# A change to a kernel

A Trainium2 kernel in raw Bass. Each change is traced through the code before it is run; then its result is given, and at the end why.

## The inputs

From the reference program:

~~~python
D_MODEL = 1024
BATCH = 1
SEQ = 512
DEPTH = 1
DEC_BATCH = 1
DEC_SEQ = 32
PAST_LEN = 256
CHUNK = 64
N_META = 16
ROPE_THETA = 500000.0
EPS = 1e-6
QBLOCK = 128
A_HEADS = 8
A_NOPE = 64
A_ROPE = 32
A_V = 64
A_QRANK = 256
A_KVRANK = 128
A_SCALE = (A_NOPE + A_ROPE) ** -0.5
B_HEADS = 8
B_HEAD_DIM = 64
B_ROT = B_HEAD_DIM // 4
B_SCALE = B_HEAD_DIM ** -0.5
IDX_HEADS = 8
IDX_DIM = 64
IDX_ROT = IDX_DIM // 4
IDX_TOPK = 256
IDX_W_SCALE = (IDX_HEADS * IDX_DIM) ** -0.5
PEER_HEADS = 8
PEER_DKEY = 128
N_KEYS = 128
N_EXPERTS = N_KEYS * N_KEYS
PEER_TOPK = 16
PEER_BLOCK = 256
IN_SPLITS = (A_QRANK, A_KVRANK, A_ROPE, B_HEADS * B_HEAD_DIM, B_HEAD_DIM, B_HEAD_DIM,
             IDX_HEADS * IDX_DIM, IDX_HEADS, IDX_DIM, D_MODEL, D_MODEL)
IN_COLS = A_QRANK + A_KVRANK + A_ROPE + B_HEADS * B_HEAD_DIM + 2 * B_HEAD_DIM + IDX_HEADS * IDX_DIM + IDX_HEADS + IDX_DIM + 2 * D_MODEL
kernel_name = 'hybrid_mla_dsa_peer_stream_step'
~~~

The reference program's inputs, by name, type and shape:

~~~text
x_prompt: float32 [1, 512, 1024]
x_sample: float32 [1, 32, 1024]
cache_a_latent: float32 [1, 1, 256, 128]
cache_a_kpe: float32 [1, 1, 256, 32]
cache_b_k: float32 [1, 1, 256, 64]
cache_b_v: float32 [1, 1, 256, 64]
cache_b_idx_k: float32 [1, 1, 256, 64]
meta_tokens: float32 [16, 1024]
ln1_g: float32 [1, 1024]
w_in: float32 [1, 1024, 3688]
a_q_norm_g: float32 [1, 256]
a_kv_norm_g: float32 [1, 128]
a_w_uq: float32 [1, 256, 768]
a_w_ukv: float32 [1, 128, 1024]
a_qk_g: float32 [1, 2, 96]
b_qk_g: float32 [1, 2, 64]
w_o_a: float32 [1, 512, 1024]
w_o_b: float32 [1, 512, 1024]
w_out: float32 [1, 1024, 1024]
ln2_g: float32 [1, 1024]
peer_wq: float32 [1, 1024, 1024]
peer_subkeys: float32 [1, 8, 2, 128, 64]
peer_u: float32 [1, 16384, 1024]
peer_v: float32 [1, 16384, 1024]
~~~

## The kernel

This version passes the check below. Parts that the changes do not touch are left out, as marked.

~~~python
import numpy as np
import concourse.bass as bass
from concourse import mybir
F32 = mybir.dt.float32
F32R = mybir.dt.float32r
BF16 = mybir.dt.bfloat16
U32 = mybir.dt.uint32
ALU = mybir.AluOpType
ACT = mybir.ActivationFunctionType
AX_X = mybir.AxisListType.X
P = 128
D = 1024
DC = D // P
SEQ, DEC, META, PAST = 512, 32, 16, 256
TOK = SEQ + DEC + META
NQ = SEQ + DEC
NT = 5
# ... lines 18 to 24 left out
H = 8
NOPE, ROPE, AV = 64, 32, 64
AQK = NOPE + ROPE
QRANK, KVRANK = 256, 128
HD = 64
BROT = HD // 4
A_SCALE = AQK ** -0.5
B_SCALE = HD ** -0.5
# ... lines 33 to 37 left out
C_B = C_KPE + ROPE
NPAIR = H + 1
C_BV = C_B + NPAIR * 2 * HD
C_IW = C_BV + HD
COLS = C_IW + H
PJ = COLS // 4
assert PJ * 4 == COLS and PJ <= 512
NKEY = 128
PH = 8
TOPE = 16
SLOTS = PH * TOPE
HALF = NQ // 2
HIDE = -1e30
NEG = -3.0e38
# ... lines 52 to 57 stand in the diff
G_KN = G_Q + AQK
TABS = 2 * ROPE + 2 * BROT
# ... lines 60 to 75 left out
        self.nc, self.at = nc, at
# ... lines 77 to 94 left out
def project(nc, io, m, sem):
    pl = Plan(nc, m.free)
# ... lines 97 to 104 left out
    gains = pl("gains", [P, GAINS])
    tabs = pl("tabs", [P, NT, TABS])
# ... lines 107 to 109 left out
    pl = Plan(nc, m.ring + 2 * 4 * H * DEC)
# ... lines 111 to 114 left out
    ln1, qg = m.ln1, m.qg
# ... lines 116 to 120 left out
    ident = m.ident
# ... lines 122 to 130 left out
    with psum("ps_x", [P, DC, P]) as ps_x, psum("ps_pj", [P, 2, 512]) as ps_pj, \
            psum("ps_tr", [P, 2, 4, P]) as ps_tr, psum("ps_mm", [P, 2, 512]) as ps_mm, nc.Block() as block:
        s_x = [sem(f"a_x{n}") for n in range(2)]
# ... lines 134 to 142 left out
        s_xs = sem("a_xs")
# ... lines 144 to 176 left out
        earlier = {4: 5, 0: 6}
# ... lines 178 to 182 left out
        def _(sp):
            sp.dma_start(x2[0][0:DEC, :], io.x_sample[:, :]).then_inc(s_x[0], 16)
            sp.dma_start(x2[0][DEC:DEC + META, :], io.meta_tokens[:, :]).then_inc(s_x[0], 16)
            sp.dma_start(latc[:, :], io.lat_t[:, :]).then_inc(s_early, 16)
            sp.dma_start(w_ukv[:, :], io.w_ukv[:, :]).then_inc(s_early, 16)
            sp.dma_start(x2[1][:, :], io.x_prompt[0:P, :]).then_inc(s_x[1], 16)
            sp.dma_start(ln1[:, :], io.ln1[:, :]).then_inc(s_ln, 16)
# ... lines 190 to 195 stand in the diff
            for c in range(2, 4):
                sp.dma_start(w_tok[:, c, :, :], io.w_tok[c, :, :, :]).then_inc(s_win[c], 16)
# ... lines 198 to 217 left out
        def _(pool):
            nc.gpsimd.memset(ident[:, :], 0.0).then_inc(s_ident, 1)
# ... lines 220 to 224 left out
        def _(act):
            act.dma_start(m.bik_at(KCACHE, PAST)[0:HD], io.bk_t[:, :]).then_inc(s_cache, 16)
            act.dma_start(m.bik_at(KCACHE, PAST)[HD:P], io.ik_t[:, :]).then_inc(s_cache, 16)
# ... lines 228 to 244 left out
            def tr_out(key):
# ... lines 246 to 248 left out
                bank = ps_tr[:, n % 2, :, :]
# ... lines 250 to 291 left out
            def root_rows(t):
                lo = 0 if t < NT else 16
# ... lines 294 to 333 left out
        def _(dve):
# ... lines 335 to 340 left out
            def x_scale(t):
                r, n = rows_of(t), nth[t]
                dve.wait_ge(s_x[n], 16 if t < 4 else 32)
                x, st = x2[n], stx[:, n, :]
                step(v.tensor_tensor_reduce(out=xs[0:r, :], in0=x[0:r, :], in1=x[0:r, :], scale=1.0, scalar=0.0,
                                            op0=ALU.mult, op1=ALU.add, accum_out=st[0:r, 0:1]), s_step)
                v.tensor_scalar(st[:, 1:2], st[:, 0:1], 1.0 / D, EPS, ALU.mult, ALU.add).then_inc(s_ms_x, 1)
                dve.wait_ge(s_rt_x, n + 1)
                step(v.reciprocal(st[:, 3:4], st[:, 2:3]), s_step)
                step(v.tensor_scalar(x[0:r, :], x[0:r, :], st[0:r, 3:4], None, ALU.mult), s_xs)
# ... lines 351 to 366 left out
            def latent_norm(t):
# ... lines 368 to 386 left out
                tab = tabs[0:r, t, :]
                step(rotate(buf[:, C_KPE:C_B].unsqueeze(1), tab[:, 0:ROPE], tab[:, ROPE:2 * ROPE], 1, ROPE // 2),
                     s_step)
            def head_norm(t):
# ... lines 391 to 409 left out
                tab = tabs[0:r, t, :]
                heads = buf[:, C_B:C_BV].rearrange("p (n k) -> p n k", n=2 * NPAIR)
                step(rotate(heads[:, :, 0:BROT], tab[:, 2 * ROPE:2 * ROPE + BROT],
                            tab[:, 2 * ROPE + BROT:TABS], 2 * NPAIR, BROT // 2), s_norm)
            def qk_norm(t):
# ... lines 415 to 417 left out
                lo = 0 if new else 16
# ... lines 419 to 446 left out
                if new:
                    tab = tabs[0:r, t, :]
# ... lines 449 to 464 left out
        def _(pe):
# ... lines 466 to 574 left out
GROUP = 32
GROUPS = P // GROUP
SG = SLOTS // GROUPS
PH2 = PH // GROUPS
# ... lines 579 to 586 left out
QD = D // GROUPS
WRING = 4
UNITS = 3 * H
# ... lines 590 to 602 stand in the diff
TANH = float(np.sqrt(2.0 / np.pi))
def first_block(i):
    return BLOCKS.index((i, 0))
def blocks_of(i):
    return [n for n, b in enumerate(BLOCKS) if b[0] == i]
def blocks_through(p):
    return sum(b[0] <= PASSES[p][-1] for b in BLOCKS)
# ... lines 610 to 615 left out
        self.res = self.out + 4
# ... lines 617 to 628 left out
def places(nc, m):
    pl = Plan(nc, m.mid)
# ... lines 631 to 652 left out
    m.xb = [pl(f"xb{i}", [P, D]) for i in range(2)]
    m.hrows = [pl(f"hrows{i}", [P, D]) for i in range(2)]
    m.st = pl("st", [P, 2, 4])
    m.px = pl("px", [P, 4])
    m.pst = pl("pst", [P, 3, NSUMS])
    m.inv_n = pl("invn", [P, NSUMS])
    m.wch = [pl(f"wch{i}", [P, D]) for i in range(WRING)]
# ... lines 660 to 688 left out
    first = Plan(nc, m.ring)
# ... lines 690 to 696 left out
    first = Plan(nc, m.late)
    m.qh0 = first("qh0", [P, PH, DEC])
    m.sc0 = first("sc0", [P, 1, PH2, 2, NKEY])
    m.wide_h = first("wideh", [P, DC, P + 2 * DEC])
# ... lines 701 to 707 stand in the diff
    oab, qh, score = m.oab, m.qh, m.score
    rel, logit, prob = ([x[:, a, :] for a in range(2)] for x in (m.rel, m.logit, m.prob))
    prob_t = [m.prob_t[:, a, :, :] for a in range(2)]
    ln1, qg, px, pst, inv_n = m.ln1, m.qg, m.px, m.pst, m.inv_n
    pr = m.sg[:, :, :, :].rearrange("p a j k -> p (a j k)")[:, 0:COLS]
    pairs = pr[:, C_B:C_BV].rearrange("p (n k) -> p n k", n=NPAIR)
    xin = m.qh[:, :, :].rearrange("p h k -> p (h k)")
    junk = m.oab[:, :, :].rearrange("p x c -> p (x c)")
# ... lines 716 to 721 left out
    gains = m.prob_t[:, :, :, :].rearrange("p a j k -> p (a j k)")[:, 0:GAINS]
    tab = m.prob_t[:, :, :, :].rearrange("p a j k -> p (a j k)")[:, GAINS:GAINS + TABS]
    early, early_t, best, mx, total, inv, sg, part = m.early, m.early_t, m.best, m.mx, m.total, m.inv, m.sg, m.part
    xb, hrows, st, wch, sc, work, cand, top, val = m.xb, m.hrows, m.st, m.wch, m.sc, m.work, m.cand, m.top, m.val
# ... lines 726 to 737 left out
    few_small = few_a[:, 6 * FEW:6 * FEW + 32]
    few_iw, few_mx = few_small[:, 0:2], few_small[:, 2:10].rearrange("p (n k) -> p n k", n=4)
# ... lines 740 to 746 stand in the diff
        return sc if i else sc0
    def at_of(i):
        return slice(0, P) if i else slice(P, P + DEC)
# ... lines 750 to 758 left out
        return sum(queries(i) for i in PASSES[p])
# ... lines 760 to 797 left out
    def few_valued():
        return ps_v[:, 0:4 * AV].rearrange("p (n d) -> p n d", n=4)
# ... lines 800 to 814 stand in the diff
    U_AT, V_AT = J_AT + 13, J_AT + 15
    loads = [(p, j) for p in range(NP)
             for j in (list(range(J_AT, V_AT + 1)) + list(range(CHUNKS)) if p else range(2 * SOON, K_AT))]
    place = {x: n for n, x in enumerate(loads)}
    def slot_of(p, j):
        return place[(p, j)] % WRING
    def loads_of(p, j):
# ... lines 822 to 828 stand in the diff
        n = 6 if p else 8
        j, r = divmod(k, n)
# ... lines 831 to 838 left out
    with psum("ps_h", [P, D]) as ps_h, psum("ps_v", [P, QD]) as ps_v, \
# ... lines 840 to 847 stand in the diff
        s_xt = sem("s_xt")
        s_ht = sem("s_ht")
# ... lines 850 to 867 left out
        s_x = [sem(f"s_x{a}") for a in range(2)]
        s_wl = [sem(f"s_wl{i}") for i in range(WRING)]
        s_wu = [sem(f"s_wu{i}") for i in range(WRING)]
# ... lines 871 to 896 left out
        s_av = sem("s_av")
# ... lines 898 to 907 left out
        s_xs = sem("s_xs")
# ... lines 909 to 915 stand in the diff
        s_rep = sem("s_rep")
# ... lines 917 to 931 left out
        def _(sp):
# ... lines 933 to 942 stand in the diff
            def load_gate(p, n):
                j, a = divmod(n, 2)
                load(p, G_AT + n, io.w_gate[DC * a + j, :, :, :].rearrange("p c k -> p (c k)"))
            def load_x(i):
                t = tile(i)
                if i >= 2:
                    sp.wait_ge(s_xc, first_block(i - 1))
                if t < 4:
                    sp.dma_start(xb[i % 2][:, :], io.x_prompt[P * t:P * (t + 1), :]).then_inc(s_x[i % 2], 16)
                else:
                    sp.dma_start(xb[i % 2][0:DEC, :], io.x_sample[:, :]).then_inc(s_x[i % 2], 16)
            for p, members in enumerate(PASSES):
# ... lines 955 to 967 stand in the diff
                    for n in range(WRING):
                        load_gate(p, n)
# ... lines 970 to 995 stand in the diff
        @block.gpsimd
        def _(pool):
# ... lines 998 to 1001 left out
            for h in range(H):
                here, cols = slice(META * h, META * (h + 1)), slice(AV * h, AV * (h + 1))
                pool.dma_start(vm[here, 0, cols], m.va_of(4)[DEC:DEC + META, h, :]).then_inc(s_vm, 16)
                pool.dma_start(vm[here, 1, cols], m.vb_of(4)[DEC:DEC + META, :]).then_inc(s_vm, 16)
            for c in range(NCOL):
# ... lines 1007 to 1009 left out
                elif k == 0:
# ... lines 1011 to 1017 stand in the diff
                pool.indirect_dma_start(rows[c % RING][:, :, :].rearrange("p a d -> p (a d)"), None,
                                        io.peer_uv[:, :], at).then_inc(s_uv[c % RING], 16)
        @block.tensor
        def _(pe):
            def turn_x(i):
                pe.wait_ge(s_xsn, i - 1)
                pe.wait_ge(s_sc, first_block(i) + 1)
# ... lines 1025 to 1028 left out
            def projection(p, i, c, n):
                if n == 0:
                    pe.wait_ge(s_ht, 2 * (i - 1))
                    if c >= 2:
                        pe.wait_ge(s_prq, 4 * (i - 2) + c - 1)
                for j in (4 * c + 2 * n, 4 * c + 2 * n + 1) if c < 3 else (12,):
                    cols, deep = (512, 2) if c < 3 else (COLS - 3 * 512, DC)
                    w = use(p, J_AT + j)[:, 0:cols * deep].rearrange("p (c k) -> p c k", c=deep)
                    for b in range(deep):
                        k = 2 * (j % 4) + b
# ... lines 1039 to 1044 stand in the diff
                    ins = nc.tensor.transpose(ps_f[:, 4, P * j:P * (j + 1)], src, ident[:, :])
                ins.then_inc(s_lt, 1)
            def up(p, i):
                pe.wait_ge(s_ltc, i - 1)
                pe.wait_ge(s_prq, 4 * (i - 1))
                w = [use(p, U_AT + k) for k in range(2)]
                for j in range(2):
                    for k in range(2):
                        ins = nc.tensor.matmul(ps_f[:, 2 + j, 0:4 * AQK], cq[:, k, :], w[k][:, 4 * AQK * j:4 * AQK * (j + 1)],
# ... lines 1054 to 1059 stand in the diff
                ins.then_inc(s_wu[slot_of(p, V_AT)], 1)
            def turn_pairs(i):
# ... lines 1062 to 1068 left out
            def turn_heads(i):
                pe.wait_ge(s_qk, i - 1)
                for bank, src, g in ((3, qf, 0), (4, qf, 1), (0, kf, 0), (1, kf, 1)):
                    if bank < 2:
                        pe.wait_ge(s_pairc, 3 * (i - 2) + bank + 1)
# ... lines 1074 to 1076 left out
            def scores(i, u):
# ... lines 1078 to 1083 left out
                if u >= back:
                    before, _ = unit(u - back)
# ... lines 1086 to 1172 left out
            def few_values(n):
                pe.wait_ge(s_fptc, n + 1)
                for j, (c, r, row) in enumerate(few_chunks):
                    first, final = j == 0, j == len(few_chunks) - 1
# ... lines 1177 to 1199 left out
            def use(p, j):
                pe.wait_ge(s_wl[slot_of(p, j)], 16 * loads_of(p, j))
                return wch[slot_of(p, j)]
            def gate(p, j, a):
# ... lines 1204 to 1211 left out
                ins.then_inc(s_wu[slot_of(p, G_AT + 2 * j + a)], 1)
            def blend(p, j):
                n = width_of(p)
                if j == 0:
                    pe.wait_ge(s_otc, 2 * (PASSES[p][-1] + 1))
# ... lines 1217 to 1225 left out
                ins.then_inc(s_wu[slot_of(p, Z_AT + j)], 1)
            def out(p, k):
# ... lines 1228 to 1238 left out
                ins.then_inc(s_wu[slot_of(p, O_AT + k)], 1)
            def turn_rows(i):
                q = queries(i)
                pe.wait_ge(s_xs, i + 1)
# ... lines 1243 to 1247 left out
            def ask(p, n):
                x = width_of(p)
                if n == 0:
                    pe.wait_ge(s_h2, 2 * (PASSES[p][-1] + 1))
                if n >= 2:
                    pe.wait_ge(s_qc, PH * p + n - 1)
                w = use(p, Q_AT + n)[:, :].rearrange("p (c k) -> p c k", c=DC)
                for k in range(DC):
                    ins = nc.tensor.matmul(ps_f[:, 2 + n % 2, 0:x], w[:, k, :], h_of(p)[:, k, 0:x],
                                           start=(k == 0), stop=(k == DC - 1))
# ... lines 1258 to 1277 stand in the diff
                    w = (k - lag) // U
# ... lines 1279 to 1290 stand in the diff
                            up(p, i)
                        if x == 23:
# ... lines 1293 to 1321 left out
                    if k == at.turn:
                        turn_out(members[-1])
                    if at.mix <= k < at.mix + DC:
                        blend(p, k - at.mix)
# ... lines 1326 to 1331 stand in the diff
                    if at.ask <= k < at.ask + PH:
                        ask(p, k - at.ask)
                        if p == 0 and k == at.ask + GROUPS:
# ... lines 1335 to 1341 left out
            def spread(n):
                i, g = BLOCKS[n]
                here = slice(GROUP * g, GROUP * (g + 1))
# ... lines 1345 to 1387 left out
        def _(act):
            def root_x(i):
                act.wait_ge(s_msx, i - 1)
                nc.scalar.activation(px[:, 2:3], px[:, 1:2], ACT.Sqrt).then_inc(s_rtx, 1)
            def projected(p, i, c):
                if c == 0:
                    act.wait_ge(s_mt, DC * p)
                last_w = J_AT + min(4 * c + 3, 12)
# ... lines 1396 to 1401 stand in the diff
            def latents_out(i):
                act.wait_ge(s_lt, i - 1)
                for j in range(2):
                    nc.scalar.activation(cq[:, j, :], ps_f[:, 4, P * j:P * (j + 1)], ACT.Copy, scale=qg[:, j:j + 1])
                nc.scalar.copy(lat, ps_f[:, 4, 2 * P:3 * P]).then_inc(s_ltc, 1)
            def up_out(p, i):
                act.wait_ge(s_xt, 2 * (i - 1))
                act.wait_ge(s_wu[slot_of(p, V_AT)], uses_of(p, V_AT))
                for j in range(2):
                    nc.scalar.copy(qf[:, 4 * j:4 * j + 4, :],
                                   ps_f[:, 2 + j, 0:4 * AQK].rearrange("p (h c) -> p h c", h=4)).then_inc(s_upc, 1)
                for j in range(2):
                    kv = ps_f[:, j, :].rearrange("p (h c) -> p h c", h=4)
                    nc.scalar.copy(kf[:, 4 * j:4 * j + 4, 0:NOPE], kv[:, :, 0:NOPE])
                    nc.scalar.copy(m.va_of(tile(i))[:, 4 * j:4 * j + 4, :], kv[:, :, NOPE:]).then_inc(s_upc, 1)
# ... lines 1417 to 1419 left out
            def pairs_out(p, i):
                last_w = O_AT + DC - 1
                act.wait_ge(s_wu[slot_of(p - 1, last_w)], uses_of(p - 1, last_w))
                for g in range(3):
                    act.wait_ge(s_pair, 3 * (i - 2) + g + 1)
                    if g < 2:
                        nc.scalar.copy(buf_b[:, 4 * g:4 * g + 4, :],
                                       ps_f[:, g, :].rearrange("p (j k) -> p j k", j=4)).then_inc(s_pairc, 1)
                    else:
                        nc.scalar.copy(m.bik_at(META + P * tile(i), P), ps_f[:, 2, 0:P]).then_inc(s_pairc, 1)
            def heads_made(p, i):
                last_w = Z_AT + DC - 1
                act.wait_ge(s_wu[slot_of(p - 1, last_w)], uses_of(p - 1, last_w))
                for n, bank in enumerate((3, 4, 0, 1)):
# ... lines 1434 to 1436 left out
                    nc.scalar.copy(dst, ps_f[0:AQK, bank, :].rearrange("p (j k) -> p j k", j=4)).then_inc(s_qkc, 1)
# ... lines 1438 to 1475 left out
            def few_exponential(n):
# ... lines 1477 to 1479 left out
                nc.scalar.activation(few_prob[n % 2], few_logit[n % 2], ACT.Exp, bias=few_mx[:, n, 1:2],
                                     scale=A_SCALE if n < 2 else B_SCALE,
                                     accum_out=few_total[:, n:n + 1]).then_inc(s_fprob, 1)
            def few_turned_out(n):
# ... lines 1484 to 1487 left out
                nc.scalar.copy(few_t[n % 2][0:DEC, 2, :], few_turned()[0:DEC, 2, :]).then_inc(s_fptc, 1)
            def few_heads_out():
                act.wait_ge(s_fot, 1)
                src = ps_h[:, 0:512].rearrange("p (x c r k) -> p x c r k", x=2, c=4, r=2)
                for r in range(2):
                    here = slice(AV * r, AV * (r + 1))
# ... lines 1494 to 1496 left out
            def early_out(i, u):
# ... lines 1498 to 1501 left out
                nc.scalar.copy(early_t[:, :], turned()[:, 0, :]).then_inc(s_pmc, 1)
            def heads_out(p, i):
                q = queries(i)
                for x in range(2):
                    act.wait_ge(s_ot, 2 * (i - 1) + x + 1)
                    nc.scalar.copy(ot_of(p)[:, x, :, at_of(i)], heads_at()[:, x, :, 0:q]).then_inc(s_otc, 1)
            def tanh_gates(p, j):
                last_w = G_AT + 2 * j + 1
                act.wait_ge(s_wu[slot_of(p, last_w)], uses_of(p, last_w))
                if j == 0 and p:
                    act.wait_ge(s_new, 16 * 5 * p)
                nc.scalar.activation(sg_of(p)[:, :, j, 0:width_of(p)], gated(p), ACT.Tanh, scale=0.5).then_inc(s_sig, 1)
# ... lines 1514 to 1516 left out
            def columns(p, i):
                q = queries(i)
                for j in range(2):
# ... lines 1520 to 1524 left out
                    nc.scalar.copy(h_of(p)[:, 4 * j:4 * j + 4, at_of(i)], src).then_inc(s_h2, 1)
            def asked(p, n):
                act.wait_ge(s_wu[slot_of(p, Q_AT + n)], uses_of(p, Q_AT + n))
                for i in PASSES[p]:
                    ins = nc.scalar.copy(asked_of(i)[:, ASKED[n], 0:queries(i)], ps_f[:, 2 + n % 2, at_of(i)])
# ... lines 1530 to 1544 stand in the diff
                    w = (k - lag) // U
                    u = w % UNITS
# ... lines 1547 to 1558 stand in the diff
                            latents_out(i)
                        if x == 17:
# ... lines 1561 to 1615 left out
            def diagonals(c):
                s = c % KEEP
                act.wait_ge(s_arg, c // 2 + 1)
                nc.scalar.activation(tan[:, s:s + 2], arg[:, s:s + 2], ACT.Tanh, scale=TANH).then_inc(s_tan, 1)
                act.wait_ge(s_tan, c // 2 + 1)
                for j in range(2):
                    nc.scalar.activation(weight[:, s + j:s + j + 1], tan[:, s + j:s + j + 1], ACT.Identity,
                                         scale=lead[:, s + j:s + j + 1], bias=lead[:, s + j:s + j + 1]).then_inc(s_w, 1)
                for j in range(2):
# ... lines 1625 to 1627 left out
                    nc.scalar.activation(diag[:, (c + j) % DRING, :], sel[:, :], ACT.Copy,
                                         scale=weight[:, s + j:s + j + 1]).then_inc(s_diag, 1)
            def block_out(n):
                i, g = BLOCKS[n]
                act.wait_ge(s_pv, SG * (n + 1))
                if n >= 2:
                    act.wait_ge(s_out[n % 2], 16 * GROUPS * (n // 2))
                nc.scalar.copy(yo[:, n % 2, :], ps_v[:, :]).then_inc(s_yo, 1)
                act.wait_ge(s_yo, n + 1)
                t = tile(i)
                for a in range(GROUPS):
                    dst = io.y_prompt[P * t + GROUP * g:P * t + GROUP * (g + 1), :] if t < 4 else io.y_sample[:, :]
                    act.dma_start(dst[:, QD * a:QD * (a + 1)], yo[GROUP * a:GROUP * (a + 1), n % 2, :]).then_inc(s_out[n % 2], 16)
# ... lines 1641 to 1657 left out
        @block.vector
        def _(dve):
# ... lines 1660 to 1674 stand in the diff
                    dve.wait_ge(s_wu[slot_of(p - 1, last_w)], uses_of(p - 1, last_w))
                for j in range(2):
                    dve.wait_ge(s_xt, 2 * (i - 2) + j + 1)
                    v.tensor_tensor(buf_h[:, 4 * j:4 * j + 4, :], ps_f[:, j, :].rearrange("p (c k) -> p c k", c=4),
                                    last(ln1[:, 4 * j:4 * j + 4], P), ALU.mult).then_inc(s_ht, 1)
            def latent_sums(i):
                dve.wait_ge(s_prq, 4 * (i - 2) + 1)
                for n, (lo, hi) in enumerate(((0, C_KV), (C_KV, C_KPE))):
                    step(v.tensor_tensor_reduce(out=sq[:, lo:hi], in0=pr[:, lo:hi], in1=pr[:, lo:hi], scale=1.0, scalar=0.0,
                                                op0=ALU.mult, op1=ALU.add, accum_out=pst[:, 0, n:n + 1]), s_step)
# ... lines 1685 to 1691 stand in the diff
                step(v.scalar_tensor_tensor(out=pr[:, C_KV:C_KPE], in0=pr[:, C_KV:C_KPE], scalar=pst[:, 2, 1:2],
                                            in1=gains[:, 0:G_KPE], op0=ALU.mult, op1=ALU.mult), s_latn)
# ... lines 1694 to 1727 left out
            def pair_spin(i):
# ... lines 1729 to 1731 left out
                heads = pr[:, C_B:C_BV].rearrange("p (n k) -> p n k", n=2 * NPAIR)
# ... lines 1733 to 1789 left out
            def normalise(i, u):
                kind, _ = unit(u)
# ... lines 1792 to 1799 left out
            def few_weigh():
                dve.wait_ge(s_fw, 1)
                w = ps_v[:, 0:H].rearrange("p (g a) -> p a g", a=GROUPS)
                for a in range(GROUPS):
                    here = slice(GROUP * a, GROUP * (a + 1))
# ... lines 1805 to 1820 left out
            def few_logits(n):
# ... lines 1822 to 1824 left out
                step(v.tensor_tensor_reduce(out=few_logit[n % 2], in0=few_scored(), in1=bias_a[:, 0:FEW] if n < 2 else few_bias,
                                            scale=1.0, scalar=NEG, op0=ALU.add, op1=ALU.max,
# ... lines 1827 to 1834 left out
            def merged(p, j):
# ... lines 1836 to 1838 left out
                dve.wait_ge(s_wu[slot_of(p, Z_AT + j)], uses_of(p, Z_AT + j))
# ... lines 1840 to 1842 left out
            def residual(p, i):
                q = queries(i)
                x, sums = xb[i % 2], st[:, i % 2, :]
                dve.wait_ge(s_x[i % 2], 16 * (i // 2 + 1))
                if i >= 2:
                    dve.wait_ge(s_h, first_block(i - 1))
                last_w = O_AT + DC - 1
                dve.wait_ge(s_wu[slot_of(p, last_w)], uses_of(p, last_w))
# ... lines 1851 to 1860 left out
                v.tensor_scalar(sums[:, 1:2], sums[:, 0:1], 1.0 / D, EPS, ALU.mult, ALU.add).then_inc(s_ms, 1)
            def norm(p, i):
# ... lines 1863 to 1872 stand in the diff
                    w = (k - lag) // U
                    u = w % UNITS
# ... lines 1875 to 1886 stand in the diff
                            latent_sums(i)
# ... lines 1888 to 1985 left out
            def first_choose(h):
                here = slice(TOPE * h, TOPE * (h + 1))
# ... lines 1988 to 2008 left out
                v.scalar_tensor_tensor(out=index[:, 0, here].bitcast(U32), in0=pick[:, 0, here], scalar=float(NKEY),
                                       in1=pick[:, 1, here], op0=ALU.mult, op1=ALU.add).then_inc(s_pick, 1)
# ... lines 2011 to 2057 left out
def hybrid_step(nc, io):
    m = Names()
    m.end = 229344
    pl = Plan(nc, BASE)
# ... lines 2062 to 2067 stand in the diff
    va = pl("va", [P, 4, H, AV])
    vb = pl("vb", [P, 4, HD])
    m.mid = pl.at
    m.cached = m.end - 4 * ((H + 1) * (KEYS - KCACHE) + 3 * (H * AV + HD))
    pl = Plan(nc, m.cached)
# ... lines 2073 to 2088 left out
        return va[:, t, :, :] if t < 4 else va_c[:, t - 4, :, :]
    def vb_of(t):
# ... lines 2091 to 2096 stand in the diff
def rotary_tables():
    pos = np.concatenate([META + np.arange(SEQ), PAST + np.arange(DEC), np.arange(META)]).astype(np.float32)
    parts = []
    for rot in (ROPE, BROT):
        half = rot // 2
# ... lines 2102 to 2108 left out
def lay_out(x):
# ... lines 2110 to 2118 left out
    row = np.zeros((13, P, D), np.float32)
    row[0:12] = whole[:, :, :, 0:3 * 512].reshape(4, 2, P, 3, 512).transpose(3, 0, 2, 1, 4).reshape(12, P, D)
    rest = whole[:, :, :, 3 * 512:].reshape(DC, P, COLS - 3 * 512).transpose(1, 0, 2).reshape(P, -1)
# ... lines 2122 to 2130 stand in the diff
    return {
        "x_prompt": a["x_prompt"][0], "x_sample": a["x_sample"][0], "meta_tokens": a["meta_tokens"],
        "w_tok": np.concatenate([cq, ckv, kpe, pairs, bv, iw], 1).reshape(DC, P, 4, PJ).transpose(2, 1, 0, 3),
        "w_row": row,
# ... lines 2135 to 2141 stand in the diff
        "bk_t": a["cache_b_k"][0, 0].T, "ik_t": a["cache_b_idx_k"][0, 0].T, "cache_bv": a["cache_b_v"][0, 0],
# ... lines 2143 to 2149 stand in the diff
_OUTS += [(f"new_{s}_{i}", (n, w)) for s, n in (("p", META + SEQ), ("s", DEC))
          for i, w in enumerate((KVRANK, ROPE, HD, HD, HD))]
# ... lines 2152 to 2155 left out
    io = Names()
# ... lines 2157 to 2161 left out
        io.__dict__[name] = t
# ... lines 2163 to 2165 left out
    io.y_prompt, io.y_sample = outs["y_prompt"], outs["y_sample"]
    io.new_p = [outs[f"new_p_{i}"] for i in range(5)]
    io.new_s = [outs[f"new_s_{i}"] for i in range(5)]
# ... lines 2169 to 2172 left out
~~~

## The check

Each version is built for the chip and then run in the instruction-level simulator with its race detector on. The run must end, and the outputs must be finite and agree with the reference within bounds. A version can fail by a data race, a semaphore race, a deadlock, NaN or inf, wrong values, a read of memory that it has not written, or a refusal by the build. The simulator fills memory that was never written with NaN and refuses most reads of bytes that still belong to an earlier tile.

## Change 1, to the kernel above

~~~diff
--- before.py
+++ after.py
@@ -52,6 +52,8 @@
 TAKEN = -3.3e38
 SEEN = -3.2e38
 GAINS = KVRANK + ROPE + NPAIR * HD + AQK + NOPE
+BROWS = (D + GAINS) // P
+assert BROWS * P == D + GAINS
 G_KPE = KVRANK
 G_B = G_KPE + ROPE
 G_Q = G_B + NPAIR * HD
@@ -190,6 +192,7 @@
             sp.dma_start(kpec[:, :, :], io.cache_kpe[:, :].rearrange("(a p) r -> p a r", p=P)).then_inc(s_gain, 16)
             sp.dma_start(w_tok[:, 0, :, :], io.w_tok[0, :, :, :]).then_inc(s_win[0], 16)
             sp.dma_start(gains[:, :], io.gains[:, :]).then_inc(s_gain, 16)
+            sp.dma_start(m.brow[0:BROWS, :], io.brow[:, :]).then_inc(m.s_brow, 16)
             sp.dma_start(w_tok[:, 1, :, :], io.w_tok[1, :, :, :]).then_inc(s_win[1], 16)
             sp.dma_start(tabs[:, :, :], io.tabs[:, :, :]).then_inc(s_small, 16)
             sp.dma_start(qg[:, :], io.q_gain[:, :]).then_inc(s_small, 16)
@@ -590,13 +593,14 @@
 U = 2
 PASSES = [(0, 1), (2,), (3,), (4,)]
 NP = len(PASSES)
-CHUNKS = 3 * DC + DC + 1 + PH + 2
+CHUNKS = 3 * DC + DC + PH + 1
 PARTS = 11
 NSUMS = 3 + NPAIR + 3 * H
 S_Q = 3 + H + 1
 S_R = S_Q + H
 S_K = S_R + H
-START = 28
+SETTLE = 4
+START = SETTLE + 28
 FEW = PAST + DEC
 FEW_AT = (0, 3, 8, 15, 27, 34)
 CUBE = 0.044715
@@ -701,7 +705,7 @@
     soon = Plan(nc, first.at)
     m.soon = soon("soon", [P, SOON, DC, P])
     assert soon.at <= m.cached
-    m.key0 = first("key0", [P, 2, D])
+    m.key0 = first("key0", [P, D])
     assert first.at <= m.cached, (first.at, m.cached)
 def stream(nc, io, m, sem):
     vm, bias_a, bias_b, buf_q, buf_b, buf_h = m.vm, m.bias_a, m.bias_b, m.buf_q, m.buf_b, m.buf_h
@@ -740,7 +744,7 @@
     few_total, few_inv = few_small[:, 10:14], few_small[:, 14:18]
     qh0, sc0, wide_h, key0 = m.qh0, m.sc0, m.wide_h, m.key0
     hot = cand[:, :, :].rearrange("p h (i j) -> p (h i) j", i=TOPE)
-    ident = m.ident
+    ident, brow, s_brow = m.ident, m.brow, m.s_brow
     def asked_of(i):
         return qh if i else qh0
     def sc_of(i):
@@ -800,15 +804,18 @@
     few_chunks = [(0, P, 5), (P, P, 6), (PAST, DEC, 4)]
     def rows_at(i, c):
         return ps_f[:, c // 4, P * (c % 4):P * (c % 4) + P] if i else ps_f[:, 2, DEC * c:DEC * (c + 1)]
-    def key_bank(i, g):
-        return g if i else 4
+    def key_bank(i, g, k):
+        return (2 if g < 2 else 0) + k if i else 4 * k
+    def key_banks(i, g):
+        lo, x = PH2 * NKEY * (g % 2), key_bank(i, g, 0)
+        return ps_f[:, x:x + 2, lo:lo + PH2 * NKEY].rearrange("p a (h k) -> p h a k", h=PH2)
     def gated(p):
         n = width_of(p)
         return ps_f[:, 3, 0:2 * n].rearrange("p (a k) -> p a k", a=2)
     def blended(p, j):
         n = width_of(p)
         return ps_f[:, 2 + j % 2, 0:2 * n].rearrange("p (a k) -> p a k", a=2)
-    G_AT, Z_AT, O_AT, LN_AT, Q_AT = 0, 2 * DC, 3 * DC, 4 * DC, 4 * DC + 1
+    G_AT, Z_AT, O_AT, Q_AT = 0, 2 * DC, 3 * DC, 4 * DC
     ASKED = [PH2 * a + b for b in range(PH2) for a in range(GROUPS)]
     K_AT = Q_AT + PH
     J_AT = CHUNKS
@@ -822,7 +829,7 @@
         return place[(p, j)] // WRING + 1
     def uses_of(p, j):
         n = place[(p, j)]
-        return sum((j < K_AT and j != LN_AT) or j >= J_AT for _, j in loads[n % WRING:n + 1:WRING])
+        return sum(j < K_AT or j >= J_AT for _, j in loads[n % WRING:n + 1:WRING])
     def gates_of(p):
         return range(0 if p else SOON, DC)
     def gate_at(p, k):
@@ -840,8 +847,10 @@
             psum("ps_f", [P, 5, 512]) as ps_f, nc.Block() as block:
         s_zero = sem("s_zero")
         s_key0 = sem("s_key0")
-        s_xin = sem("s_xin")
+        s_gb = sem("s_gb")
         s_gt = sem("s_gt")
+        s_tab = sem("s_tab")
+        s_lnb = sem("s_lnb")
         s_msx = sem("s_msx")
         s_rtx = sem("s_rtx")
         s_xsn = sem("s_xsn")
@@ -909,7 +918,7 @@
         s_hT = sem("s_hT")
         s_h2 = sem("s_h2")
         s_qc = sem("s_qc")
-        s_key = sem("s_key")
+        s_key = [sem(f"s_key_half{k}") for k in range(2)]
         s_sc = sem("s_sc")
         s_used = sem("s_used")
         s_num = sem("s_num")
@@ -933,10 +942,9 @@
             def load(p, j, src, n=D):
                 if place[(p, j)] >= WRING:
                     p0, j0 = loads[place[(p, j)] - WRING]
-                    if j0 == LN_AT:
-                        sp.wait_ge(s_xs, PASSES[p0][-1] + 1)
-                    elif K_AT <= j0 < J_AT:
-                        sp.wait_ge(s_key, blocks_through(p0) + 1)
+                    if K_AT <= j0 < J_AT:
+                        for half in range(2):
+                            sp.wait_ge(s_key[half], blocks_through(p0) + 1)
                     else:
                         sp.wait_ge(s_wu[slot_of(p0, j0)], uses_of(p0, j0))
                 sp.dma_start(wch[slot_of(p, j)][:, 0:n], src).then_inc(s_wl[slot_of(p, j)], 16)
@@ -955,13 +963,15 @@
                 if p:
                     i, = members
                     t = tile(i)
-                    sp.wait_ge(s_key, blocks_through(p - 1) + 1)
-                    sp.dma_start(xin, io.x_prompt[P * t:P * (t + 1), :]).then_inc(s_xin, 16)
                     sp.wait_ge(s_av, 2 * H * (i - 1))
-                    sp.dma_start(gains, io.gains[:, :]).then_inc(s_gt, 16)
-                    sp.dma_start(tab, io.tabs[:, t, :]).then_inc(s_gt, 16)
-                    for n in range(13):
+                    sp.dma_start(tab, io.tabs[:, t, :]).then_inc(s_tab, 16)
+                    for n in range(WRING):
                         load(p, J_AT + n, io.w_row[n, :, :])
+                    load_x(i)
+                    for n in range(WRING, 12):
+                        load(p, J_AT + n, io.w_row[n, :, :])
+                    rest = DC * (COLS - 3 * 512)
+                    load(p, J_AT + 12, io.w_row[12, :, 0:rest], rest)
                     for k in range(2):
                         load(p, U_AT + k, io.w_uq[:, k, :], H * AQK)
                     load(p, V_AT, io.w_ukv[:, :])
@@ -970,26 +980,22 @@
                     sp.wait_ge(s_norm, p)
                     for dst, c0, w in OUT_COLS:
                         sp.dma_start(io.new_p[dst][META + P * t:META + P * (t + 1), :], pr[:, c0:c0 + w]).then_inc(s_new, 16)
-                    load_x(i)
                 else:
                     for n in range(2 * SOON, 2 * SOON + WRING):
                         load_gate(p, n)
                     for i in members:
                         load_x(i)
-                    for r in range(2):
-                        sp.dma_start(key0[:, r, :], io.keyb[r, :, :]).then_inc(s_key0, 16)
+                    sp.dma_start(key0[:, :], io.keyb[:, :]).then_inc(s_key0, 16)
                 for n in range(WRING + (0 if p else 2 * SOON), 2 * DC):
                     load_gate(p, n)
                 for j in range(DC):
                     load(p, Z_AT + j, io.w_o[j, :, :])
                 for k in range(DC):
                     load(p, O_AT + k, io.w_out[k, :, :])
-                load(p, LN_AT, io.ln2[:, :])
                 for n in range(PH):
                     load(p, Q_AT + n, io.peer_wq[ASKED[n], :, :, :].rearrange("p c k -> p (c k)"))
                 if p:
-                    for r in range(2):
-                        load(p, K_AT + r, io.keyb[r, :, :])
+                    load(p, K_AT, io.keyb[:, :])
             for a in range(2):
                 sp.wait_ge(s_out[a], 16 * GROUPS * ((NB + 1 - a) // 2))
             sp.wait_ge(s_new, 16 * 5 * (NP - 1))
@@ -1011,7 +1017,8 @@
                     pool.wait_ge(s_pick, n + 2)
                 if c == LATE:
                     pool.wait_ge(s_used, 1)
-                    pool.wait_ge(s_key, 1 + blocks_through(0))
+                    for half in range(2):
+                        pool.wait_ge(s_key[half], 1 + blocks_through(0))
                 if c >= RING:
                     pool.wait_ge(s_pv, c - RING + 1)
                 at = bass.IndirectOffsetOnAxis(ap=index[:, n % 2, k:k + 1].bitcast(U32), axis=0)
@@ -1039,6 +1046,19 @@
                         ins = nc.tensor.matmul(ps_f[:, 2 + c % 2, 0:cols], buf_h[:, k, :], w[:, b, :],
                                                start=(k == 0), stop=(k == DC - 1))
                     ins.then_inc(s_wu[slot_of(p, J_AT + j)], 1)
+            def row(bank, n, r):
+                return nc.tensor.matmul(ps_f[:, bank, P * n:P * (n + 1)],
+                                        ident[0:BROWS, r:r + 1].to_broadcast([BROWS, P]), brow[0:BROWS, :],
+                                        start=True, stop=True)
+            def spread_gains(i):
+                pe.wait_ge(s_ht, 2 * (i - 1))
+                for n in range(GAINS // P):
+                    ins = row(n // 4, n % 4, DC + n)
+                ins.then_inc(s_gb, 1)
+            def spread_ln2():
+                for n in range(DC):
+                    ins = row(3 + n // 4, n % 4, n)
+                ins.then_inc(s_lnb, 1)
             def turn_latents(i):
                 pe.wait_ge(s_latn, i - 1)
                 for j, src in enumerate((pr[:, 0:P], pr[:, P:2 * P], pr[:, C_KV:C_KPE])):
@@ -1054,6 +1074,7 @@
                                                start=(k == 0), stop=(k == 1))
                         if j == 1:
                             ins.then_inc(s_wu[slot_of(p, U_AT + k)], 1)
+                pe.wait_ge(s_gt, 2 * (i - 1))
                 w = use(p, V_AT)
                 for j in range(2):
                     ins = nc.tensor.matmul(ps_f[:, j, :], lat, w[:, 512 * j:512 * (j + 1)], start=True, stop=True)
@@ -1258,20 +1279,23 @@
                 ins.then_inc(s_wu[slot_of(p, Q_AT + n)], 1)
             def key_scores(p, i, g, heads=range(PH2)):
                 pe.wait_ge(s_qc, PH * p + GROUPS * (heads[-1] + 1))
-                if heads[0]:
+                if i == 0 and heads[0]:
                     pe.wait_ge(s_sc, 1)
-                if p:
-                    w = [use(p, K_AT + r)[:, :].rearrange("p (h k) -> p h k", h=4) for r in range(2)]
-                else:
-                    pe.wait_ge(s_key0, 32)
-                    w = [key0[:, r, :].rearrange("p (h k) -> p h k", h=4) for r in range(2)]
+                if i == 1 and g == 2:
+                    pe.wait_ge(s_sc, PH2)
+                if p == 0:
+                    pe.wait_ge(s_key0, 16)
+                w = (use(p, K_AT) if p else key0)[:, :].rearrange("p (h k) -> p h k", h=PH)
                 for b in heads:
                     for a in range(GROUPS):
                         h = PH2 * a + b
-                        ins = nc.tensor.matmul(ps_f[GROUP * a:GROUP * (a + 1), key_bank(i, g), 2 * NKEY * b:2 * NKEY * (b + 1)],
-                                               asked_of(i)[:, h, GROUP * g:GROUP * (g + 1)], w[h // 4][:, h % 4, :],
-                                               start=True, stop=True)
-                ins.then_inc(s_key, 1)
+                        for k in range(2):
+                            here, at = slice(HD * k, HD * (k + 1)), PH2 * NKEY * (g % 2) + NKEY * b
+                            ins = nc.tensor.matmul(ps_f[GROUP * a:GROUP * (a + 1), key_bank(i, g, k), at:at + NKEY],
+                                                   asked_of(i)[here, h, GROUP * g:GROUP * (g + 1)], w[here, h, :],
+                                                   start=True, stop=True)
+                            if b == heads[-1] and a == GROUPS - 1:
+                                ins.then_inc(s_key[k], 1)
             def front(p):
                 at, members = Ticks(p), PASSES[p]
                 def due(k, lag, low=0):
@@ -1279,12 +1303,14 @@
                     u = w % UNITS
                     return (members[-1], u) if k >= lag and (k - lag) % U == 0 and w < at.units and u >= low else None
                 for k in range(-at.base, at.all):
-                    x, i = k + START, members[0]
+                    x, i = k + START - SETTLE, members[0]
                     if k < 0:
                         if x == 5:
                             turn_x(i)
                         if 7 <= x < 14:
                             projection(p, i, (x - 7) // 2, (x - 7) % 2)
+                        if x == 8:
+                            spread_gains(i)
                         if x == 13:
                             turn_latents(i)
                         if x == 16:
@@ -1326,6 +1352,10 @@
                     if at.out <= k < at.out + 4:
                         out(p, 2 * (k - at.out))
                         out(p, 2 * (k - at.out) + 1)
+                    if k == at.res:
+                        if p == 0:
+                            pe.wait_ge(s_brow, 16)
+                        spread_ln2()
                     if k == at.rows:
                         for i in members:
                             turn_rows(i)
@@ -1396,6 +1426,12 @@
                 act.wait_ge(s_wu[slot_of(p, last_w)], uses_of(p, last_w))
                 hi = min(512 * (c + 1), COLS)
                 nc.scalar.copy(pr[:, 512 * c:hi], ps_f[:, 2 + c % 2, 0:hi - 512 * c]).then_inc(s_prq, 1)
+            def gains_out(i):
+                act.wait_ge(s_gb, i - 1)
+                act.wait_ge(s_av, 2 * H * (i - 1))
+                for n in range(2):
+                    hi = min(512 * (n + 1), GAINS)
+                    nc.scalar.copy(gains[:, 512 * n:hi], ps_f[:, n, 0:hi - 512 * n]).then_inc(s_gt, 1)
             def root_latents(i):
                 act.wait_ge(s_msl, i - 1)
                 nc.scalar.activation(pst[:, 2, 0:2], pst[:, 1, 0:2], ACT.Sqrt).then_inc(s_rtl, 1)
@@ -1530,15 +1566,17 @@
                 ins.then_inc(s_qc, 1)
             def scores_out(i, g):
                 n = first_block(i) + g
-                act.wait_ge(s_key, n + 2)
+                for half in range(2):
+                    act.wait_ge(s_key[half], first_block(i) + g // 2 * 2 + 3)
                 if g == 0 and i >= 2:
                     act.wait_ge(s_used, n)
-                nc.scalar.copy(sc_of(i)[:, g, :, :, :].rearrange("p h a k -> p (h a k)"), ps_f[:, key_bank(i, g), :]
-                               ).then_inc(s_sc, 1)
+                nc.scalar.copy(sc_of(i)[:, g, :, :, :], key_banks(i, g)).then_inc(s_sc, 1)
             def first_scores_out(h):
-                act.wait_ge(s_key, h + 1)
-                nc.scalar.copy(sc0[:, 0, h, :, :].rearrange("p a k -> p (a k)"),
-                               ps_f[:, key_bank(0, 0), 2 * NKEY * h:2 * NKEY * (h + 1)]).then_inc(s_sc, 1)
+                for half in range(2):
+                    act.wait_ge(s_key[half], h + 1)
+                for k in range(2):
+                    ins = nc.scalar.copy(sc0[:, 0, h, k, :], ps_f[:, key_bank(0, 0, k), NKEY * h:NKEY * (h + 1)])
+                ins.then_inc(s_sc, 1)
             def front(p):
                 at, members = Ticks(p), PASSES[p]
                 def due(k, lag, low=0, high=UNITS):
@@ -1547,12 +1585,14 @@
                     here = k >= lag and (k - lag) % U == 0 and w < at.units and low <= u < high
                     return (members[-1], u) if here else None
                 for k in range(-at.base, at.all):
-                    x, i = k + START, members[0]
+                    x, i = k + START - SETTLE, members[0]
                     if k < 0:
                         if x == 3:
                             root_x(i)
                         if x in (9, 11, 13, 15):
                             projected(p, i, (x - 9) // 2)
+                        if x == 10:
+                            gains_out(i)
                         if x == 11:
                             root_latents(i)
                         if x == 14:
@@ -1660,15 +1700,17 @@
             step = Chain(dve)
             v = nc.vector
             def x_sum(i):
-                dve.wait_ge(s_xin, 16 * (i - 1))
+                dve.wait_ge(s_x[i % 2], 16 * (i // 2 + 1))
                 dve.wait_ge(s_ot, 2 * (i - 1))
-                step(v.tensor_tensor_reduce(out=junk, in0=xin, in1=xin, scale=1.0, scalar=0.0, op0=ALU.mult, op1=ALU.add,
+                step(v.tensor_tensor_reduce(out=junk, in0=xb[i % 2][:, :], in1=xb[i % 2][:, :], scale=1.0, scalar=0.0, op0=ALU.mult, op1=ALU.add,
                                             accum_out=px[:, 0:1]), s_step)
                 v.tensor_scalar(px[:, 1:2], px[:, 0:1], 1.0 / D, EPS, ALU.mult, ALU.add).then_inc(s_msx, 1)
-            def x_scale(i):
+            def x_scale(p, i):
                 dve.wait_ge(s_rtx, i - 1)
+                for half in range(2):
+                    dve.wait_ge(s_key[half], blocks_through(p - 1) + 1)
                 step(v.reciprocal(px[:, 3:4], px[:, 2:3]), s_step)
-                step(v.tensor_scalar(xin, xin, px[:, 3:4], None, ALU.mult), s_xsn)
+                step(v.tensor_scalar(xin, xb[i % 2][:, :], px[:, 3:4], None, ALU.mult), s_xsn)
             def x_columns(p, i):
                 if p >= 2:
                     last_w = Q_AT + PH - 1
@@ -1685,7 +1727,8 @@
                 step(v.tensor_tensor(pst[:, 1, 0:2], pst[:, 0, 0:2], inv_n[:, 0:2], ALU.mult), s_step)
                 v.tensor_scalar(pst[:, 1, 0:2], pst[:, 1, 0:2], EPS, None, ALU.add).then_inc(s_msl, 1)
             def latent_norm(i):
-                dve.wait_ge(s_gt, 32 * (i - 1))
+                dve.wait_ge(s_gt, 2 * (i - 1))
+                dve.wait_ge(s_tab, 16 * (i - 1))
                 dve.wait_ge(s_rtl, i - 1)
                 step(v.reciprocal(pst[:, 2, 0:2], pst[:, 2, 0:2]), s_step)
                 v.tensor_scalar(pr[:, 0:C_KV], pr[:, 0:C_KV], pst[:, 2, 0:1], None, ALU.mult)
@@ -1863,10 +1906,10 @@
                 q, sums = queries(i), st[:, i % 2, :]
                 dve.wait_ge(s_rt, i + 1)
                 step(v.reciprocal(sums[:, 3:4], sums[:, 2:3]), s_step)
-                slot = slot_of(p, LN_AT)
-                dve.wait_ge(s_wl[slot], 16 * loads_of(p, LN_AT))
+                dve.wait_ge(s_lnb, p + 1)
                 step(v.scalar_tensor_tensor(out=hrows[i % 2][0:q, :], in0=xb[i % 2][0:q, :], scalar=sums[0:q, 3:4],
-                                            in1=wch[slot][0:q, :], op0=ALU.mult, op1=ALU.mult), s_xs)
+                                            in1=ps_f[0:q, 3:5, :].rearrange("p a k -> p (a k)"), op0=ALU.mult,
+                                            op1=ALU.mult), s_xs)
             def front(p):
                 at, members = Ticks(p), PASSES[p]
                 def due(k, lag, low=0, high=UNITS):
@@ -1875,12 +1918,12 @@
                     here = k >= lag and (k - lag) % U == 0 and w < at.units and low <= u < high
                     return (members[-1], u) if here else None
                 for k in range(-at.base, at.all):
-                    x, i = k + START, members[0]
+                    x, i = k + START - SETTLE, members[0]
                     if k < 0:
                         if x == 2:
                             x_sum(i)
                         if x == 4:
-                            x_scale(i)
+                            x_scale(p, i)
                         if x == 6:
                             x_columns(p, i)
                         if x == 10:
@@ -2062,6 +2105,7 @@
     m.ident = pl("ident", [P, P])
     m.iw = pl("iw", [P, NT, H])
     m.ln1 = pl("ln1", [P, DC])
+    m.brow = pl("brow", [P, P])
     m.qg = pl("qg", [P, 2])
     kt = pl("kt", [P, H, KPROMPT])
     bik = pl("bik", [P, KPROMPT])
@@ -2091,6 +2135,7 @@
         return vb[:, t, :] if t < 4 else vb_c[:, t - 4, :]
     m.kt_of, m.bik_of, m.kt_at, m.bik_at, m.va_of, m.vb_of = kt_of, bik_of, kt_at, bik_at, va_of, vb_of
     sem = nc.alloc_semaphore
+    m.s_brow = sem("s_brow")
     places(nc, m)
     project(nc, io, m, sem)
     stream(nc, io, m, sem)
@@ -2122,9 +2167,6 @@
     row[12, :, 0:rest.shape[1]] = rest
     w_o = np.stack([rows(a["w_o_a"][0]), rows(a["w_o_b"][0])])
     subkeys = a["peer_subkeys"][0]
-    keyb = np.zeros((PH, 2, HD, 2, NKEY), np.float32)
-    for k in range(2):
-        keyb[:, k, :, k, :] = subkeys[:, k].transpose(0, 2, 1)
     g = a["a_qk_g"][0]
     gains = np.concatenate([a["a_kv_norm_g"][0], g[1, NOPE:], np.tile(a["b_qk_g"][0, 0], H), a["b_qk_g"][0, 1],
                             g[0], g[1, :NOPE]])
@@ -2135,7 +2177,7 @@
         "w_gate": gate,
         "tabs": rotary_tables(),
         "gains": np.broadcast_to(gains, (P, GAINS)),
-        "ln1": a["ln1_g"][0].reshape(DC, P).T, "ln2": np.broadcast_to(a["ln2_g"][0], (P, D)),
+        "ln1": a["ln1_g"][0].reshape(DC, P).T, "brow": np.concatenate([a["ln2_g"][0], gains]).reshape(BROWS, P),
         "q_gain": a["a_q_norm_g"][0].reshape(2, P).T,
         "w_uq": rows(a["a_w_uq"][0]), "w_ukv": a["a_w_ukv"][0],
         "lat_t": a["cache_a_latent"][0, 0].T, "cache_kpe": a["cache_a_kpe"][0, 0],
@@ -2143,7 +2185,7 @@
         "w_o": w_o.reshape(2, P, 4, DC, P).transpose(3, 1, 0, 2, 4).reshape(DC, P, D),
         "w_out": a["w_out"][0].reshape(DC, P, D),
         "peer_wq": a["peer_wq"][0].reshape(DC, P, PH, P).transpose(2, 1, 0, 3),
-        "keyb": keyb.reshape(2, 4, P, 2 * NKEY).transpose(0, 2, 1, 3).reshape(2, P, D),
+        "keyb": subkeys.transpose(1, 3, 0, 2).reshape(P, PH * NKEY),
         "peer_uv": np.concatenate([a["peer_u"][0], a["peer_v"][0]], axis=1),
     }
 _OUTS = [("y_prompt", (SEQ, D)), ("y_sample", (DEC, D))]
~~~

### Trace

1. The hunks in order.
- `BROWS` = (D+GAINS)/P, with an assert.
- `project`: an SP load of `m.brow`, counted on `m.s_brow`.
- `CHUNKS` changes, and `START = SETTLE + 28`.
- `key0` halves to `[P, D]`.
- `key_bank` takes `k`, and `key_banks` is new.
- `LN_AT` goes, and with it its cases in `uses_of` and `load`.
- Semaphores: `s_xin` out; `s_gb`, `s_tab`, `s_lnb` in; `s_key` becomes a pair.
- SP: `xin` and `gains` loads out, `load_x` earlier, `w_row[12]` shortened, one key load.
- PE: `row`, `spread_gains`, `spread_ln2`, a wait in `up`, `key_scores` by halves.
- ACT: `gains_out`, `scores_out`, `first_scores_out`.
- DVE: `x_sum`, `x_scale`, `latent_norm`, `norm`.
- Host: `brow`, `keyb`.

2. Constants. GAINS = 128+32+576+96+64 = 896, and 1024+896 = 1920 = 15*128, so BROWS = 15. `brow` rows 0..7 hold ln2 and rows 8..14 hold the gains. `spread_gains` uses `DC + n`, n = 0..6, rows 8..14. `spread_ln2` uses rows 0..7. Both match the concatenation.

3. What does `row` compute? The stationary operand is column r of `ident[0:15]` repeated 128 times and the moving one is `brow[0:15, :]`. Each output partition gets brow[r, :]. `ident` is the identity that the transposes already use; `brow` lies in the same base plan. Only the 15 loaded partitions are read. Both operands start at partition 0, in SBUF, and the output is 128 columns of one bank. All are `start=True` single matmuls, so no accumulation state is carried.

4. Who orders the `brow` load? It adds 16 to `m.s_brow`, allocated before `project`. PE waits 16 at `k == at.res` in pass 0, before the first `spread_ln2`. `spread_gains` first runs in pass 1, later on that PE queue. Closed.

5. Chunk arithmetic. G 0..15, Z 16..23, O 24..31, Q 32..39, K 40, so CHUNKS = 41 and J_AT = 41, U_AT = 54, V_AT = 56. Pass 0 ends with Q4..Q7; pass 1 begins with J0, which replaces Q4 and waits its `s_wu`. For pass 2, J0..J2 replace Q5..Q7 and J3 replaces K of pass 1, waiting on both `s_key` halves at blocks_through(1)+1 = 10. Increments per half: 2 for i = 0, 4 for i = 1, 4 for i = 2, total 10. `uses_of` omits only K. The load order in SP (J0..3, J4..11, J12, U, V, G...) equals `loads`. Closed.

6. `w_row[12]`: COLS = 416+1152+64+8 = 1640, so 104*8 = 832 columns are loaded. `projection` reads `cols*deep` = 832. No unwritten tail is read.

7. `spread_gains`, i = 2. Banks 0 and 1 last held the turned x; PE waits `s_ht` 2, given after DVE has read both banks. Projection at the time writes banks 2, 3. Seven rows fill bank 0 whole and 384 columns of bank 1. `gains_out` copies 0:512 and 512:896. `s_gb` 1 precedes; `s_av` 16 frees `prob_t`. The next writer of banks 0 and 1 is the second half of `up`, which now waits `s_gt` 2. For i = 4 the values are `s_gb` 3, `s_gt` 6, `s_av` 48. Gains and `tab` occupy different columns, and DVE waits both `s_gt` and `s_tab`. Closed.

8. Could `gains_out` lock ACT? It sits at x = 10. PE issues its rows at x = 8 after the first projection; that needs only `s_ht` and the J0..J3 loads. Projection c = 2 needs `s_prq` from `projected` at x = 9. No cycle appears in these lines.

9. `norm` reads `ps_f[0:q, 3:5, :]`, one PSUM input beside an SBUF one, which VectorE may take. `spread_ln2` increments `s_lnb` on the eighth row, and matmuls complete in program order as the Trainium skill states for TensorE. `ask` next writes bank 3, but waits `s_h2`, which follows `turn_rows` and so `s_xs`. The earlier contents of bank 3, the blend of j = 7, is read by `merged`. The wait between that and `out`, and the banks `out` writes, are in left-out lines; no conflict can be shown from the printed ones.

10. Key banks. For i = 0: k = 0 in bank 0, k = 1 in bank 4. For i >= 1: g 0,1 in banks 2 and 3, g 2,3 in banks 0 and 1. Column offset is 256*(g%2) + 128*b, at most 384, ending at 512. The Trainium skill's PSUM page warns that two row tiles may not write one bank × quadrant at once. Here k selects the row tile (partitions 0..63 or 64..127), and the two always go to different banks. Closed by the bank index.

11. Can a key matmul overwrite a bank still being read? Banks 2 and 3 hold asked queries; the wait `s_qc` 8p+8 covers all eight. Pass 0, heads 0: wait 4, banks 0 and 4, whose rows and ln2 were read before `s_h2`. Heads 1: `s_sc` 1. For i = 1, g = 2: `s_sc` 2, after `first_scores_out(1)` has read bank 0. The following pass's `turn_x` waits `s_sc` first_block(2)+1 = 6, every score copy so far. Closed.

12. `scores_out`: i = 1, g = 0 and 1 wait 1+0+3 = 4; increments by then are 2+2 = 4. g = 2, 3 wait 6. i = 2, g = 0 waits 8 = 6+2. So ACT reads a bank pair only after both blocks in it are written. The stronger wait needs PE to reach g+1 without an ACT item behind this copy; the placement of the calls is left out.

13. Shapes: `key_banks` gives [P, 2, 2, 128] as p h a k, equal to `sc[:, g]`. `keyb` transposed (1,3,0,2) gives (2, 64, 8, 128), so partition 64k+d, head h, key n; `w[here, h, :]` agrees. One `key0` load gives 16, the value waited for.

14. Moved x. `x_sum` waits `s_x[0]` 32 for i = 2, the second load of xb[0]. `load_x(3)` waits `s_xc` 5, all blocks of i = 1, the former owner of xb[1]. `x_scale` writes `xin`, laid over `qh`, after both key halves reach blocks_through(p-1)+1, so the last reader is done. `residual` changes xb later on the same DVE. Could SP wait on `s_xc` while that block needs DVE past `x_sum`? SETTLE leaves the front work for i = 3 four more ticks, which is likely enough. The increment itself is in left-out lines.

15. Space: `brow` adds 512 bytes below `m.mid`, and `key0` gives back 4096 in its plan. The other plans' totals cannot be formed.

16. Weighing. All printed counts, banks and layouts agree. The riskiest new access is the split key scores with two row tiles at once; `key_bank(i, g, k)` and the pair of semaphores close it. Residual doubt lies in unseen tick placement and space. The forecast is a pass.

Verdict before the run: it passes the check (chance of passing: 76 in 100).

### Result

The version passed the check. It also gave the right result on a Trainium2 chip.

## Why change 1 passed

A near version failed with a data race:

~~~text
PsumBankConflict: PSUM bank conflict (core 0): Activation READ(ps_f) and the earlier PE WRITE(ps_f) both use PSUM bank 5, partitions 0-31, and nothing orders them: the earlier instruction is PE instruction #679 and engine Activation is only synchronized with PE instructions through #670.
Prior Instruction I-4180 :  PE Matmult out=[dt.float32@ps_f_set+1408:[[2560, 32], [1, 128]]] in=[dt.float32@key0_138_set+128:[[1024, 64], [1, 128]], dt.float32@qh_69_set+160:[[1024, 64], [1, 32]]] start_tensor_calc=True stop_tensor_calc=True tile_size=(64, 32) tile_position=(0, 0) 
[cut]
~~~

From that version to this one (the hunks that bear on the fault; 5 others are left out):

~~~diff
--- before.py
+++ after.py
@@ -1294,5 +1295,6 @@
                                                    asked_of(i)[here, h, GROUP * g:GROUP * (g + 1)], w[here, h, :],
                                                    start=True, stop=True)
-                ins.then_inc(s_key, 1)
+                            if b == heads[-1] and a == GROUPS - 1:
+                                ins.then_inc(s_key[k], 1)
             def front(p):
                 at, members = Ticks(p), PASSES[p]
@@ -1565,11 +1567,15 @@
             def scores_out(i, g):
                 n = first_block(i) + g
-                act.wait_ge(s_key, n + 2)
+                for half in range(2):
+                    act.wait_ge(s_key[half], first_block(i) + g // 2 * 2 + 3)
                 if g == 0 and i >= 2:
                     act.wait_ge(s_used, n)
                 nc.scalar.copy(sc_of(i)[:, g, :, :, :], key_banks(i, g)).then_inc(s_sc, 1)
             def first_scores_out(h):
-                act.wait_ge(s_key, h + 1)
-                nc.scalar.copy(sc0[:, 0, h, :, :], key_banks(0, 0)[:, h, :, :]).then_inc(s_sc, 1)
+                for half in range(2):
+                    act.wait_ge(s_key[half], h + 1)
+                for k in range(2):
+                    ins = nc.scalar.copy(sc0[:, 0, h, k, :], ps_f[:, key_bank(0, 0, k), NKEY * h:NKEY * (h + 1)])
+                ins.then_inc(s_sc, 1)
             def front(p):
                 at, members = Ticks(p), PASSES[p]
~~~

Two query blocks of a pair now share banks: `key_bank` gives g = 0 and 1 banks 2 and 3, in different columns. A PSUM conflict goes by bank and quadrant, not by column; the message and the Trainium skill's PSUM page agree. The line that keeps it right is `act.wait_ge(s_key[half], first_block(i) + g // 2 * 2 + 3)`. For i = 1, g = 0 it asks 4, which is two increments for i = 0 plus both blocks of the pair.

The near version waited `n + 2` = 3, met when g = 0 ended. Its message fits exactly. Offset 1408 is column 384 of `ps_f` bank 2. `key0` +128 is head 1, and `qh` +160 is head 1, g = 1. Eight matmuls of b = 0 precede that one, so #679 is the ninth after #670, the last of g = 0. The Activation reader is not named by function; it is likely `scores_out(1, 0)`.

The two-semaphore increment, `ins.then_inc(s_key[k], 1)`, changes which matmuls signal. By itself it would not delay that read past g = 1. Whether the split was needed is not run separately, and the skill's tensor engine page gives matmul completion in program order. The near version on a chip is not run; the PSUM page makes such an overlap an error with wrong reads.

The trace in hindsight. Step 12 decided it: it recounts the wait as 4, 6 and 8 and concludes that both blocks of a bank pair are written first. Step 16 places the weight on the row-tile split and the semaphore pair, while the near run broke on the wait count that step 12 closes. The tails of steps 9, 12, 14 and 15 rested on left-out lines: the banks `out` writes, the placement of `scores_out`, the increment of `s_xc`, the space totals. In step 14, that the four ticks of SETTLE are enough was a guess. The pass shows no fault from these in the check, and the right result on the chip adds one run there.

To carry over. When a change packs two blocks' matmul outputs into different columns of one PSUM bank and quadrant, check that the reader of the first block waits for the last matmul of the second, or that the matmuls of the second wait for that reader, since a conflict goes by bank and quadrant.
